# A change to a kernel

A Trainium2 kernel in raw Bass. Each change is traced through the code before it is run; then its result is given, and at the end why.

## The inputs

From the reference program:

~~~python
D_MODEL = 1024
BATCH = 1
SEQ = 512
DEPTH = 2
DEC_BATCH = 8
DEC_SEQ = 1
PAST_LEN = 4096
PAGE_SIZE = 128
N_MEM = 256
E_SSM = D_MODEL // 2
SSM_GROUP = 16
N_SSM_GROUPS = E_SSM // SSM_GROUP
SSM_STATE = 64
DT_MIN = 1e-3
DT_MAX = 1e-1
E_CONV = D_MODEL // 2
CONV_WIDTH = 31
E_XATT = D_MODEL // 2
N_XHEADS = 4
XHEAD_DIM = E_XATT // N_XHEADS
EPS = 1e-6
IN_SIZES = (E_SSM, E_SSM, 2 * E_CONV, E_CONV, E_XATT, E_XATT, D_MODEL, D_MODEL, D_MODEL)
IN_TOTAL = int(sum(IN_SIZES))
IN_SPLITS = [int(v) for v in np.cumsum(IN_SIZES)[:-1]]
kernel_name = "s5_conformer_memxattn_gated_hybrid_step"
~~~

The reference program's inputs, by name, type and shape:

~~~text
x_prompt: float32 [1, 512, 1024]
x_sample: float32 [8, 1, 1024]
mem_prompt: float32 [1, 256, 1024]
state_ssm_re: float32 [2, 8, 32, 64]
state_ssm_im: float32 [2, 8, 32, 64]
state_conv: float32 [2, 8, 30, 512]
cache_mem_k: float32 [2, 8, 256, 4, 128]
cache_mem_v: float32 [2, 8, 256, 4, 128]
norm_g: float32 [2, 1024]
w_in: float32 [2, 1024, 6656]
ssm_a_re: float32 [2, 32, 64]
ssm_a_im: float32 [2, 32, 64]
ssm_log_dt: float32 [2, 32]
ssm_b_re: float32 [2, 32, 64, 16]
ssm_b_im: float32 [2, 32, 64, 16]
ssm_c_re: float32 [2, 32, 16, 64]
ssm_c_im: float32 [2, 32, 16, 64]
ssm_d: float32 [2, 512]
w_glu: float32 [2, 512, 512]
b_glu: float32 [2, 512]
w_br_ssm: float32 [2, 512, 1024]
conv_w: float32 [2, 31, 512]
conv_b: float32 [2, 512]
conv_ln_g: float32 [2, 512]
conv_ln_b: float32 [2, 512]
w_br_conv: float32 [2, 512, 1024]
mem_norm_g: float32 [2, 1024]
w_k: float32 [2, 1024, 512]
w_v: float32 [2, 1024, 512]
w_br_xatt: float32 [2, 512, 1024]
w_out: float32 [2, 1024, 1024]
final_norm_g: float32 [1024]
~~~

## The kernel

This version passes the check below. Parts that the changes do not touch are left out, as marked.

~~~python
from contextlib import ExitStack
import concourse.bass as bass
from concourse import mybir
F32 = mybir.dt.float32
F32R = mybir.dt.float32r
ALU = mybir.AluOpType
ACT = mybir.ActivationFunctionType
AX = mybir.AxisListType
P = 128
D = 1024
SEQ = 512
LAYERS = 2
NB = 8
MEM = 256
KT = D // P
E = 512
ET = E // P
# ... lines 18 to 21 left out
T = 8
C = SEQ // T
TAPS = 31
HC = 4 * C + 4
EPS = 1e-6
SCALE = P ** -0.5
XC = NB + 1 + C
UC = NB + C + NB
YC = NB + C
UNITS = 60
# ... lines 32 to 36 left out
class Steps:
    def __init__(self, eng, sem):
        self.eng, self.sem, self.n = eng, sem, 0
    def run(self, ins, behind=0):
        self.n += 1
        ins.then_inc(self.sem, 1)
        if behind < self.n:
            self.eng.wait_ge(self.sem, self.n - behind)
# ... lines 45 to 47 left out
def build(nc, x_prompt, x_sample, mem_prompt, state_ssm_re, state_ssm_im, state_conv, cache_mem_k,
# ... lines 49 to 53 left out
    def sb(name, shape, dt=F32):
        return ctx.enter_context(nc.sbuf_tensor(name, shape, dt))
    def sem(name):
        return ctx.enter_context(nc.semaphore(name))
    with ctx:
# ... lines 59 to 67 left out
        sg = sb("sg", [P, 2, 2, HC])
# ... lines 69 to 71 left out
        vec = sb("vec", [P, 88])
        cw = sb("cw", [P, TAPS * ET])
# ... lines 74 to 81 left out
        v_s = sb("v_s", [P, ET, NB])
        v_last = sb("v_last", [P, ET, 32])
# ... lines 84 to 93 left out
        def at(base, off, limit, name, shape, dt=F32):
# ... lines 95 to 109 left out
        vx = at(v_at, 0, 10**6, "vx", [P, ET, 16, C + 4])
# ... lines 111 to 121 left out
        wt = zr("wt", 2048, [P, 2, QH, T * H])
# ... lines 123 to 128 left out
        kb = rr("kb", 0, [P, 4, 2, E])
        ktok = rr("ktok", 4096, [P, 2, E])
        ps = rr("ps", 4096, [32, MEM])
        pm = zr("pm", 5216, [P, 2, NB, 32])
        qrow = zr("qrow", 4608, [NB, E])
        qs = zr("qs", 5120, [P, HEADS, NB])
        qk = zr("qk", 5152, [P, 2, E])
        sK = zr("sK", 6176, [P, 2, NB * HEADS])
        vtok = rr("vtok", 5120, [P, 2, E])
        kT = rr("kT", 6144, [P, HEADS, MEM])
        pr = rr("pr", 7168, [P, 2, HEADS, MEM])
        oxs = rr("oxs", 7168, [32, E])
# ... lines 141 to 146 left out
        V = rr("V", 4608, [P, 2, QH, T + 1, H])
        Mt = rr("Mt", 6912, [P, G // 2, T * H])
        X = rr("X", 8960, [P, 2, QH, XC + NB])
        t1 = rr("t1", 10256, [P, QH * (T + 1) * H])
        t2 = rr("t2", 11408, [P, QH * (T + 1) * H])
        br = rr("br", 0, [P, 3, ET, 2, HC])
        cv = at(v_at, 0, 10**6, "cv", [P, ET, 2, 2, 2 * (C + 4) * 2])
        cs = rr("cs", 8320, [P, ET, NB, TAPS])
        cst = rr("cst", 9312, [P, NB, TAPS])
        crw = rr("crw", 9560, [120, 2, E])
        lst = rr("lst", 11624, [P, 2, HC])
        mj = rr("mj", 12144, [P, 2, HC])
        kt = at(wd_at, 0, 24 * P, "kt", [2 * H, QH, T * H])
        cacc = at(wd_at, 16 * P, 24 * P, "cacc", [P, 2, T, C])
        so = rr("so", 12664, [P, 4, P])
        nst = rr("nst", 11624, [32, E])
        nss = rr("nss", 12144, [NB, E])
# ... lines 164 to 167 left out
        acc_ps = [ctx.enter_context(nc.psum_tensor(f"acc{i}", [P, 2, 512], F32)) for i in range(2)]
        mp = ctx.enter_context(nc.psum_tensor("mp", [P, 4, 512], F32))
        u_dram = nc.dram_tensor("u_scratch", (E, 2, HC), F32).ap()
        y_dram = nc.dram_tensor("y_scratch", (E, 2, HC), F32).ap()
        k_dram = nc.dram_tensor("k_scratch", (G, H, T * H), F32).ap()
# ... lines 173 to 183 left out
        sm = {n: sem(n) for n in """
            x_in mem_in consts x_tr x_ev mem_sq mem_var mem_rt mem_nrm mem_tr mem_ev mem_out fin_sq fin_used
            fin_var fin_rt fin_y fin_tr fin_ev fin_out0 fin_out1 fin_out2 fin_out3 fin_out_s""".split()}
        entered = {e: sem(f"entered_{e}") for e in ("sp", "pe")}
        per = """
# ... lines 189 to 193 left out
            oxs_ev=1 oxT_tr=1 ox_done=1 u_ev=4 u_out=16 U_clear=1 U_in=192 val_ev=8 v_done=4 v_last_done=4
# ... lines 195 to 198 left out
            br_x_done=1 glu_sg=4 br_a_done=4 gate_sg=24 sg_free=32 m_done=8 x_sum=8 z_ev=1 acc_ready0=45
            acc_ready1=45 acc_free0=45 acc_free1=45 d_loaded0=272 d_loaded1=272""".split()
        per = {n: int(k) for n, k in (x.split("=") for x in per)}
        sm.update({n: sem(n) for n in per})
        acc_ready, acc_free, d_loaded = ([sm[f"{n}{i}"] for i in range(2)] for n in ("acc_ready", "acc_free", "d_loaded"))
# ... lines 204 to 222 stand in the diff
            return cv[:, i, 1, :, 0:HC]
        def g3(ap):
            return ap[:, :, :, 0:4 * C]
        block = ctx.enter_context(nc.Block())
        @block.sync
        def _(sp):
            xp = x_prompt[0].rearrange("(c i s) d -> s c i d", s=2, i=4)
            for s in range(2):
                sp.dma_start(xrow[s * C:(s + 1) * C, :, :], xp[s]).then_inc(sm["x_in"], 16)
# ... lines 232 to 236 left out
            def ring_load(src, slot, n):
                sp.wait_ge(w_staged_free, n + 1)
                sp.dma_start(w_st[:, slot, :].rearrange("p (k c) -> p k c", c=P), src).then_inc(w_loaded[slot], 16)
            with sp.Fori(0, LAYERS) as l:
# ... lines 241 to 245 left out
                def section(name, pairs, cols, first=0, src=win):
                    sp.sem_inc(entered["sp"], 1)
                    with sp.Fori(first, first + pairs) as it:
                        for k, col in enumerate(cols):
# ... lines 250 to 256 stand in the diff
                        (20, 4, conv_b[l].rearrange("(k p) -> k p", p=P)),
                        (24, 4, conv_ln_g[l].rearrange("(k p) -> k p", p=P)),
                        (28, 4, conv_ln_b[l].rearrange("(k p) -> k p", p=P)),
# ... lines 260 to 263 left out
                for r0, n, src in rows:
                    sp.dma_start(prow[r0:r0 + n, :], src).then_inc(sm["p_in"], 16)
                sp.dma_start(cwrow[:, :], conv_w[l].rearrange("k (i c) -> (k i) c", c=P)).then_inc(sm["p_in"], 16)
                sp.dma_start(drow[:, :], ssm_d[l].rearrange("(q x) -> q x", x=2 * H)).then_inc(sm["p_in"], 16)
                def kv_load(i):
                    src = (w_k, w_v)[i // 4][l].rearrange("(k p) c -> p k c", p=P)
                    if i >= 2:
                        if i - 2 == 3:
                            wait(sp, l, "acc_ready0", 1)
                        else:
                            wait(sp, l, "kv_used", i - 1 - (i > 5))
                    sp.dma_start(w_dir[:, i % 2, 0:2 * E].rearrange("p (k c) -> p k c", c=E),
                                 src[:, 2 * (i % 4):2 * (i % 4) + 2, :]).then_inc(d_loaded[i % 2], 16)
                kv_load(0)
                kv_load(1)
                for ri, src in enumerate((ssm_c_re, ssm_c_im)):
                    for half in range(2):
                        for e in range(2):
                            cv = src[l].rearrange("(f q e) h p -> f e q h p", e=2, f=2)[half, e]
                            sp.dma_start(crow[:, ri, half, e * S:(e + 1) * S], cv).then_inc(sm["c_in"], 16)
                for ri, src in enumerate((ssm_b_re, ssm_b_im)):
                    bv = src[l].rearrange("(q e) p h -> e p q h", e=2)
                    for e in range(2):
                        sp.dma_start(bT[e * S:(e + 1) * S, ri, :, :], bv[e]).then_inc(sm["b_in"], 16)
                for ri, src in enumerate((state_ssm_re, state_ssm_im)):
# ... lines 289 to 295 stand in the diff
                section("u", 2, straight(0))
                def cache_load(cache, b):
                    sp.dma_start(kb[:, b % 4, :, :], cache[l, b].rearrange("(m p) h d -> p m (h d)", p=P)).then_inc(sm[f"kb_in{b % 4}"], 16)
# ... lines 299 to 321 stand in the diff
                Ug = U[:, :, :, :].rearrange("p q e c -> p (q e) c")
                for t in range(T):
                    sp.dma_start(Ug[t * H:(t + 1) * H, :, NB:NB + C], ug[:, :, t // 4, (t % 4) * C:(t % 4 + 1) * C]).then_inc(sm["U_in"], 16)
                for a in range(2):
                    sp.dma_start(Ug[0:H, :, 4 * a:4 * a + 4], ug[:, :, a, 4 * C:HC]).then_inc(sm["U_in"], 16)
                    sp.dma_start(Ug[7 * H:P, :, YC + 4 * a:YC + 4 * a + 4], ug[:, :, a, 4 * C:HC]).then_inc(sm["U_in"], 16)
                def toeplitz(half):
# ... lines 329 to 337 left out
                    for s in range(T):
                        sp.dma_start(Mt[s * H:(s + 1) * H, :, s * H:], kg[:, :, 0:(T - s) * H]).then_inc(sm["m_in"], 16)
                toeplitz(0)
                section("za", 1, straight(E))
                toeplitz(1)
                section("za", 1, straight(E), first=1)
                section("zb", 1, straight(4 * E))
                sp.dma_start(conv_s[l, :, 0:TAPS - 2, :], state_conv[l, :, 1:TAPS - 1, :]).then_inc(sm["vo_out"], 16)
# ... lines 346 to 350 left out
                for t in range(T):
                    sp.dma_start(yg[:, :, t // 4, (t % 4) * C:(t % 4 + 1) * C], Ug[t * H:(t + 1) * H, :, NB:YC]).then_inc(sm["y_out"], 16)
                for a in range(2):
                    sp.dma_start(yg[:, :, a, 4 * C:HC], Ug[0:H, :, 4 * a:4 * a + 4]).then_inc(sm["y_out"], 16)
                wait(sp, l, "y_out", 160)
                sp.dma_start(u[:, :, :, :].rearrange("p i a c -> p i (a c)"), y_dram.rearrange("(i p) a c -> p i (a c)", p=P)).then_inc(sm["y_in"], 16)
                section("zb", 1, straight(4 * E), first=1)
                wait(sp, l, "acc_done", 4)
                for g in range(2):
                    sp.dma_start(w_dir[:, g, 0:2 * E].rearrange("p (k c) -> p k c", c=2 * P),
                                 w_glu[l].rearrange("(k p) c -> p k c", p=P)[:, :, g * 2 * P:(g + 1) * 2 * P]).then_inc(d_loaded[g], 16)
                branch_w = (w_br_ssm, w_br_conv, w_br_xatt)
                def branch_load(it, jj):
                    wait(sp, l, "acc_ready1", it * 6 + use["gates"] // 2 - 1 + jj)
# ... lines 365 to 368 left out
                def gate_load(it, m):
                    it, m = it + m // 6, m % 6
                    ring_load(win[:, :, bass.ds(7 * E + (m % 3) * D + (it * 2 + m // 3) * P, P)], m % 2,
                              l * UNITS + unit["gates"] + it * 6 + m)
# ... lines 373 to 381 left out
                sp.dma_start(conv_s[l, :, TAPS - 2, :], nss[:, :]).then_inc(sm["vo_out"], 16)
# ... lines 383 to 395 left out
                section("out", 4, straight(0), src=wo)
# ... lines 397 to 401 left out
            for i in range(4):
                sp.wait_ge(sm["fin_ev"], i + 1)
                for s in range(2):
                    sp.dma_start(yp[s, i], yrow[s * C:(s + 1) * C, i % 2, :]).then_inc(sm[f"fin_out{i}"], 16)
# ... lines 406 to 411 left out
        def _(pool):
# ... lines 413 to 415 left out
            pool.affine_select(out=ident[:, :], in_=ident[:, :], compare_op=ALU.not_equal, fill=1.0, base=0,
                               pattern=[[-1, P]], channel_multiplier=1).then_inc(sm["consts"], 1)
            pool.sem_inc(w_staged_free, 2)
            with pool.Fori(0, LAYERS) as l:
# ... lines 420 to 423 left out
                def pairs(name, first, count):
                    with pool.Fori(first, first + count) as it:
                        for k in range(2):
                            low(k, l * UNITS + unit[name] + it * 2 + k)
                def glu_v(i):
                    wait(pool, l, "val_ev", 2 * i + 2)
                    for a in range(2):
                        blk = vx[:, bass.ds(i, 1), 8 + 4 * a:12 + 4 * a, 4:4 + C].rearrange("p i b c -> p (i b) c")
                        pool.tensor_tensor(blk, blk, sg[:, i % 2, a, 0:4 * C].rearrange("p (b c) -> p b c", c=C), ALU.mult)
                    s = v_s[:, i, :].rearrange("p (a c) -> p a c", a=2)
# ... lines 434 to 450 stand in the diff
                pairs("out", 0, 4)
        @block.tensor
        def _(pe):
# ... lines 454 to 477 left out
            with pe.Fori(0, LAYERS) as l:
                pe.drain().then_inc(layer_left["pe"], 1)
                pe.wait_ge(layer_go, l + 1)
                def split_product(pair, use_n, slot, n, hi, lo):
                    pe.wait_ge(w_staged_free, n + 3)
                    wait(pe, l, f"acc_free{pair}", use_n + 1)
                    for k in range(KT):
                        for p, (w, x) in enumerate(((w_hi, hi), (w_lo, hi), (w_hi, lo))):
                            for a in range(2):
                                last = pe.matmul(acc_ps[pair][:, a, 0:HC], w[:, slot, k * P:(k + 1) * P], x[:, k, a, :],
                                                 start=(k == 0 and p == 0), stop=(k == KT - 1 and p == 2))
                    last.then_inc(acc_ready[pair], 1)
                def in_section(name, first, pairs):
                    pe.sem_inc(entered["pe"], 1)
                    with pe.Fori(first, first + pairs) as it:
                        for k in range(2):
                            split_product(k, it + use[name] // 2, k, l * UNITS + unit[name] + it * 2 + k, h_hi, h_lo)
# ... lines 495 to 503 left out
                transpose(mp[:, 2, P:P + TAPS * ET], cwrow[:, :], TAPS * ET)
# ... lines 505 to 515 left out
                for i in range(8):
                    wait(pe, l, f"d_loaded{i % 2}", 16 * (i // 2 + 1))
                    if i % 4 == 0:
                        wait(pe, l, f"acc_free{i // 4}", 1)
                    for kk in range(2):
                        k = 2 * (i % 4) + kk
                        for m in range(2):
                            last = pe.matmul(acc_ps[i // 4][:, m, :], memg[:, k, m * P:(m + 1) * P],
                                             w_dir[:, i % 2, kk * E:(kk + 1) * E], start=(k == 0), stop=(k == KT - 1))
# ... lines 525 to 529 left out
                wait(pe, l, "par_ev", 1)
                for hd in range(HEADS):
                    for m in range(2):
                        j = 2 * hd + m
# ... lines 534 to 539 stand in the diff
                        wait(pe, l, "q_ev", 4)
                        wait(pe, l, "kT_ev", 1)
                        wait(pe, l, "s0_ev", 1)
                        if i:
# ... lines 544 to 559 left out
                scores(0)
                wait(pe, l, "qs_done", 1)
                for hd in range(HEADS):
# ... lines 563 to 574 stand in the diff
                    wait(pe, l, "pT_ev", 3 if hd < 2 else 4)
                    if hd == 0:
                        wait(pe, l, "pT_ev", 4)
# ... lines 578 to 580 left out
                def spread(first):
                    for b in range(first, first + 4):
                        if b >= 4:
                            wait(pe, l, "kq_done", b - 3)
                        pe.matmul(mp[:, b % 4, :], ident[0:NB, b:b + 1].to_broadcast([NB, P]), qrow[:, :],
                                  start=True, stop=True).then_inc(sm["bc_done"], 1)
# ... lines 587 to 595 stand in the diff
                last.then_inc(sm["scs_done"], 1)
                in_section("zx", 0, 1)
                wait(pe, l, "ps_norm", 1)
# ... lines 599 to 629 left out
                def lag_matrices(f):
# ... lines 631 to 633 left out
                    for r in range(QH):
                        for ri in range(2):
                            last = pe.matmul(mp[0:2 * H, r // 4, (r % 4) * P:(r % 4 + 1) * P],
                                             bd[:, ri, f * QH + r, :, :].rearrange("p e h -> p (e h)"),
                                             V[:, ri, r, 0:T, :].rearrange("p t h -> p (t h)"),
                                             start=(ri == 0), stop=(ri == 1))
                    last.then_inc(sm["k_done"], 1)
                def outputs(f):
# ... lines 642 to 644 left out
                    for e in range(2):
                        for r in range(QH):
                            out = mp[:, 2 * e + r // 4, (r % 4) * YC:(r % 4 + 1) * YC]
                            pe.matmul(out, Mt[:, 2 * r + e, :], U[:, f * QH + r, e, 0:YC], start=True, stop=False)
                            for ri in range(2):
                                last = pe.matmul(out, V[e * S:(e + 1) * S, ri, r, 1:T + 1, :].rearrange("p t h -> p (t h)"),
                                                 X[e * S:(e + 1) * S, ri, r, 0:YC], start=False, stop=(ri == 1))
# ... lines 652 to 659 stand in the diff
                in_section("za", 0, 2)
                outputs(1)
                wait(pe, l, "y_ev", 8)
# ... lines 663 to 673 left out
                wait(pe, l, "v_last_done", 4)
                for i in range(ET):
                    last = transpose(mp[0:32, 3, i * P:(i + 1) * P], v_last[:, i, :], P)
                last.then_inc(sm["vs_tr"], 1)
                wait(pe, l, "sfin_ev", 1)
                for i in range(ET):
                    last = transpose(mp[0:NB, 0, i * P:(i + 1) * P], v_s[:, i, :], P)
                last.then_inc(sm["vs_tr"], 1)
                in_section("zb", 0, 1)
# ... lines 683 to 688 left out
                in_section("zb", 1, 1)
# ... lines 690 to 695 left out
                for g in range(2):
                    wait(pe, l, f"d_loaded{g}", 80)
                    for j in range(2):
                        wait(pe, l, f"acc_free{j}", use["glu"] // 2 + g + 1)
                        for k in range(ET):
                            for a in range(2):
                                last = pe.matmul(acc_ps[j][:, a, 0:HC], w_dir[:, g, k * 2 * P + j * P:k * 2 * P + (j + 1) * P],
# ... lines 703 to 705 left out
                with pe.Fori(0, 4) as it:
                    for jj in range(2):
                        for x in range(3):
                            m = jj * 3 + x
                            un = it * 6 + use["gates"] // 2 + m
                            split_product(0, un, m % 2, l * UNITS + unit["gates"] + it * 6 + m, h_hi, h_lo)
# ... lines 712 to 714 left out
                            wait(pe, l, "acc_free1", un + 1)
                            for k in range(ET):
                                for a in range(2):
                                    last = pe.matmul(acc_ps[1][:, a, 0:HC], w_dir[:, jj, (x * 4 + k) * P:(x * 4 + k + 1) * P],
# ... lines 719 to 722 left out
                with pe.Fori(0, 4) as it:
                    for k in range(2):
                        split_product(k, it + use["out"] // 2, k, l * UNITS + unit["out"] + it * 2 + k, m_hi, m_lo)
# ... lines 726 to 745 left out
        def _(act):
# ... lines 747 to 759 left out
            act.activation(xT[:, :, :, 4 * C:HC], mp[:, 0, 0:KT * NB].rearrange("p (k a c) -> p k a c", a=2, c=4), ACT.Copy).then_inc(sm["x_ev"], 1)
# ... lines 761 to 766 left out
            with act.Fori(0, LAYERS) as l:
                act.drain().then_inc(layer_left["act"], 1)
                act.wait_ge(layer_go, l + 1)
                def high(slot, loads):
                    act.wait_ge(w_loaded[slot], loads * 16)
                    act.copy(w_hi[:, slot, :], w_st[:, slot, :]).then_inc(w_hi_done, 1)
                def section(name, first, pairs, evac, bump=None):
                    with act.Fori(first, first + pairs) as it:
                        for k in range(2):
                            wait(act, l, f"acc_ready{k}", it + use[name] // 2 + 1)
                            high(k, l * (UNITS // 2) + unit[name] // 2 + it + 2)
                            evac(it, k)
                high(0, l * (UNITS // 2) + 1)
                high(1, l * (UNITS // 2) + 1)
# ... lines 781 to 786 left out
                for k in range(KT):
                    wait(act, l, "ht_done", k + 1)
                    act.copy(h_hi[:, k, :, :], ht[:, k % 2, :, :]).then_inc(sm["hhi_done"], 1)
                wait(act, l, "par_ev", 1)
                act.activation(tiny[:, 0, :], vec[:, 64:80], ACT.Exp).then_inc(sm["dt_exp"], 1)
# ... lines 792 to 794 left out
                wait(act, l, "acc_ready0", 1)
                act.copy(ktok[:, :, :], acc_ps[0][:, :, :]).then_inc(sm["kv_ev"], 1)
                wait(act, l, "kv_ev", 1)
                act.sem_inc(acc_free[0], 1)
                wait(act, l, "acc_ready1", 1)
                act.copy(vtok[:, :, :], acc_ps[1][:, :, :]).then_inc(sm["kv_ev"], 1)
                wait(act, l, "kv_ev", 2)
                act.sem_inc(acc_free[1], 1)
                wait(act, l, "kT_tr", 1)
                act.copy(kT[:, :, :].rearrange("p h m -> p (h m)"), mp[:, 2:4, :].rearrange("p b c -> p (b c)")).then_inc(sm["kT_ev"], 1)
                def tile(ap, i):
# ... lines 806 to 811 stand in the diff
                def exps(i):
                    wait(act, l, "nb_done", i + 1)
                    if i >= 2:
# ... lines 815 to 820 left out
                def keep_probabilities(i):
                    wait(act, l, "pT_tr", i + 1)
                    act.copy(pT[:, :, :, i * P:(i + 1) * P],
# ... lines 824 to 826 left out
                act.copy(qrow[:, :], mp[0:NB, 2, :]).then_inc(sm["qrow_ev"], 1)
                exps(0)
                exps(1)
                wait(act, l, "s0_ev", 1)
# ... lines 831 to 866 stand in the diff
                def to_z(x):
                    def evac(it, k):
                        act.activation(tile(z[:, x, :, :, :], it * 2 + k), acc_ps[k][:, :, 0:HC], ACT.Silu).then_inc(acc_free[k], 1)
                    return evac
                section("zx", 0, 1, to_z(2))
                wait(act, l, "pvs_done", NB)
                act.copy(oxs[:, :], mp[0:32, 2, :]).then_inc(sm["oxs_ev"], 1)
                def turned_inputs(f):
                    wait(act, l, "w_tr", f + 1)
                    for ri in range(2):
                        last = act.copy(wl[:, :, :, ri * S:(ri + 1) * S].rearrange("p q e s -> p (q e) s"),
                                        mp[:, 2 * ri:2 * ri + 2, :].rearrange("p b (x s) -> p (b x) s", s=S))
                    last.then_inc(sm["wl_ev"], 1)
                def gelu_outputs(f):
                    wait(act, l, "y_done", f + 1)
                    for e in range(2):
                        for b in range(2):
                            act.activation(U[:, f * QH + 4 * b:f * QH + 4 * b + 4, e, 0:YC],
# ... lines 885 to 892 stand in the diff
                section("za", 0, 2, to_z(0))
                gelu_outputs(1)
                section("zb", 0, 1, to_z(1))
# ... lines 896 to 898 left out
                section("zb", 1, 1, to_z(1))
                wait(act, l, "lvar_done", 1)
                act.activation(lst[:, :, :], lst[:, :, :], ACT.Sqrt).then_inc(sm["lrstd_done"], 1)
                wait(act, l, "acc_free1", use["glu"] // 2 + 1)
                act.sem_inc(sm["z_ev"], 1)
                for i in range(ET):
                    wait(act, l, f"acc_ready{i % 2}", use["glu"] // 2 + i // 2 + 1)
                    wait(act, l, "sg_free", 4 + i + 1)
                    act.activation(sg[:, i % 2, :, :], acc_ps[i % 2][:, :, 0:HC], ACT.Sigmoid,
                                   bias=vec[:, 16 + i:17 + i]).then_inc(sm["glu_sg"], 1)
                    wait(act, l, "glu_sg", i + 1)
                    act.sem_inc(acc_free[i % 2], 1)
                for i in range(ET):
                    wait(act, l, "ln_done", i + 1)
                    act.activation(acc(i), acc(i), ACT.Silu, bias=vec[:, 28 + i:29 + i]).then_inc(sm["ln_silu"], 1)
                with act.Fori(0, 4) as it:
                    for m in range(6):
                        wait(act, l, "acc_ready0", it * 6 + use["gates"] // 2 + m + 1)
                        high(m % 2, l * (UNITS // 2) + unit["gates"] // 2 + it * 3 + m // 2 + 2)
                        wait(act, l, "sg_free", it * 6 + 8 + m + 1)
                        act.activation(sg[:, m % 2, :, :], acc_ps[0][:, :, 0:HC], ACT.Sigmoid).then_inc(sm["gate_sg"], 1)
                        wait(act, l, "gate_sg", it * 6 + m + 1)
                        act.sem_inc(acc_free[0], 1)
                with act.Fori(0, 3) as it:
                    for k in range(2):
                        wait(act, l, f"acc_ready{k}", it + use["out"] // 2 + 1)
                        high(k, l * (UNITS // 2) + unit["out"] // 2 + it + 2)
# ... lines 926 to 932 left out
            for i in range(4):
# ... lines 934 to 936 left out
                act.copy(yrow[:, i % 2, :], mp[:, 2 * (i % 2):2 * (i % 2) + 2, :].rearrange("p b c -> p (b c)")).then_inc(sm["fin_ev"], 1)
            act.wait_ge(sm["fin_tr"], 5)
            act.copy(ysr[:, :], mp[0:NB, 0:2, :].rearrange("p b c -> p (b c)")).then_inc(sm["fin_ev"], 1)
        @block.vector
        def _(dve):
            steps = Steps(dve, dve_steps)
            run = steps.run
            def tt(out, a, b, op, behind=0):
                run(dve.tensor_tensor(out, a, b, op), behind)
            def ts(out, a, s1, s2, op0, op1, behind=0):
                run(dve.tensor_scalar(out, a, s1, s2, op0, op1), behind)
            def stt(out, a, s, b, op0, op1, behind=0):
                run(dve.scalar_tensor_tensor(out=out, in0=a, scalar=s, in1=b, op0=op0, op1=op1), behind)
            def cmul(dr, di, xr, xi, yr, yi, a, b):
# ... lines 951 to 955 left out
                tt(di, a, di, ALU.add)
                run(dve.tensor_copy(dr, b))
            dve.wait_ge(sm["mem_sq"], 1)
            ts(stat[:, 6:8], stat[:, 0:2], 1.0 / D, EPS, ALU.mult, ALU.add)
# ... lines 960 to 965 left out
            tt(eye2[:, :], ident[0:2 * H, 0:H], ident[0:2 * H, H:2 * H], ALU.add)
            steps.clear()
            for i in range(2):
                dve.sem_inc(acc_free[i], 1)
            dve.sem_inc(sm["sg_free"], 2)
            with dve.Fori(0, LAYERS) as l:
# ... lines 972 to 979 left out
                ts(rs[:, :, :], mp[:, 0:2, 0:HC], 1.0 / D, EPS, ALU.mult, ALU.add)
                dve.reciprocal(rs[:, :, :], rs[:, :, :]).then_inc(sm["var_done"], 1)
                wait(dve, l, "par_tr", 1)
                run(dve.tensor_copy(vec[:, :], mp[:, 2, 0:88]))
                run(dve.tensor_copy(cw[:, :], mp[:, 2, P:P + TAPS * ET]))
# ... lines 985 to 988 left out
                for k in range(KT):
                    run(dve.tensor_scalar(memg[:, k, :], memn[:, k, :], vec[:, 56 + k:57 + k], None, ALU.mult))
# ... lines 991 to 995 left out
                for k in range(KT):
                    if k >= 2:
                        h_low(k - 2)
                    stt(ht[:, k % 2, :, :], xT[:, k, :, :], vec[:, 48 + k:49 + k], rs[:, :, :], ALU.mult, ALU.mult)
# ... lines 1000 to 1006 left out
                are, aim = vec[:, 0:16], vec[:, 32:48]
# ... lines 1008 to 1010 left out
                ts(tiny[:, 4, :], tiny[:, 2, :], 1.0 / TWO_PI, ROUND, ALU.mult, ALU.add)
                run(dve.tensor_scalar(tiny[:, 4, :], tiny[:, 4, :], ROUND, None, ALU.subtract))
                stt(tiny[:, 5, :], tiny[:, 4, :], -PI2_HI, tiny[:, 2, :], ALU.mult, ALU.add)
                stt(tiny[:, 5, :], tiny[:, 4, :], -PI2_MID, tiny[:, 5, :], ALU.mult, ALU.add)
                stt(tiny[:, 5, :], tiny[:, 4, :], -PI2_LO, tiny[:, 5, :], ALU.mult, ALU.add)
                ts(tiny[:, 5, :], tiny[:, 5, :], PI_BELOW, -PI_BELOW, ALU.min, ALU.max)
                run(dve.tensor_scalar(tiny[:, 6, :], tiny[:, 5, :], -1.0, None, ALU.mult))
                tt(tiny[:, 6, :], tiny[:, 6, :], tiny[:, 5, :], ALU.min)
                run(dve.tensor_scalar(tiny[:, 6, :], tiny[:, 6, :], TWO_PI / 4, None, ALU.add))
# ... lines 1020 to 1027 left out
                tt(tiny[:, 5, :], tiny[:, 5, :], tiny[:, 6, :], ALU.add)
# ... lines 1029 to 1032 left out
                tt(tiny[:, 7, :], tiny[:, 7, :], tiny[:, 8, :], ALU.add)
# ... lines 1034 to 1043 left out
                run(dve.tensor_copy(lv[:, 0, :, :], pw[:, :, :, T]))
# ... lines 1045 to 1051 left out
                    run(dve.tensor_scalar(stat[:, 16 + 4 * i:20 + 4 * i], stat[:, 4 * i:4 * i + 4], -SCALE, None, ALU.mult))
                    dve.sem_inc(sm["nb_done"], 1)
                def probabilities(i):
                    wait(dve, l, "exp_done", i + 1)
# ... lines 1056 to 1061 stand in the diff
                scores_max(0)
# ... lines 1063 to 1068 stand in the diff
                ta, tb = (wtmp[:, i * 256:(i + 1) * 256].rearrange("p (q h) -> p q h", h=H) for i in range(2))
                cmul(bb[:, 0, :, :], bb[:, 1, :, :], bT[:, 0, :, :], bT[:, 1, :, :], bc[0], bc[1], ta, tb)
                run(dve.memset(bd[:, :, :, :, :], 0.0))
# ... lines 1072 to 1077 left out
                def input_matrices(f):
# ... lines 1079 to 1082 left out
                    p = [pw[:, i, qs, T - 1::-1].unsqueeze(3).to_broadcast([P, QH, T, H]) for i in range(2)]
                    b = [bb[:, i, qs, :].unsqueeze(2).to_broadcast([P, QH, T, H]) for i in range(2)]
                    ta = t1[:, 0:QH * T * H].rearrange("p (q s h) -> p q s h", q=QH, h=H)
                    tb = t2[:, 0:QH * T * H].rearrange("p (q s h) -> p q s h", q=QH, h=H)
                    tt(o[0], p[0], b[0], ALU.mult, behind=1)
                    tt(ta, p[1], b[1], ALU.mult, behind=2)
                    tt(o[1], p[0], b[1], ALU.mult, behind=1)
                    tt(tb, p[1], b[0], ALU.mult, behind=2)
                    tt(o[0], o[0], ta, ALU.subtract, behind=1)
                    tt(o[1], o[1], tb, ALU.add)
                    dve.sem_inc(sm["wt_done"], 1)
                def output_matrices(f):
# ... lines 1095 to 1097 left out
                    p = [pw[:, i, qs, :].unsqueeze(3).to_broadcast([P, QH, T + 1, H]) for i in range(2)]
                    c = [cT[:, i, qs, :].unsqueeze(2).to_broadcast([P, QH, T + 1, H]) for i in range(2)]
                    ta = t1[:, :].rearrange("p (q s h) -> p q s h", q=QH, h=H)
                    tb = t2[:, :].rearrange("p (q s h) -> p q s h", q=QH, h=H)
                    tt(V[:, 0], p[0], c[0], ALU.mult, behind=1)
                    tt(ta, p[1], c[1], ALU.mult, behind=2)
                    tt(V[:, 1], p[0], c[1], ALU.mult, behind=1)
                    tt(tb, p[1], c[0], ALU.mult, behind=2)
                    tt(V[:, 0], V[:, 0], ta, ALU.subtract, behind=1)
# ... lines 1107 to 1135 stand in the diff
                    tt(qk[:, :, :], kb[:, b % 4, :, :], mp[:, b % 4, :].unsqueeze(1).to_broadcast([P, 2, E]), ALU.mult)
                    run(dve.tensor_reduce(sK[:, :, b * HEADS:(b + 1) * HEADS], qk[:, :, :].rearrange("p m (h d) -> p m h d", h=HEADS),
                                          op=ALU.add, axis=AX.X))
# ... lines 1139 to 1144 left out
                run(dve.tensor_reduce(stat[0:32, 50:51], mp[0:32, 0, 0:MEM], op=ALU.max, axis=AX.X))
                run(dve.tensor_scalar(stat[0:32, 48:49], stat[0:32, 50:51], -SCALE, None, ALU.mult))
                dve.sem_inc(sm["nbs_done"], 1)
# ... lines 1148 to 1161 stand in the diff
                    run(dve.tensor_copy(q[:, hd, :, 4 * C:HC],
                                        mp[:, 3, hd * 32:(hd + 1) * 32].rearrange("p (a b h) -> p a b h", h=HEADS, a=2)[:, :, :, hd]))
                dve.sem_inc(sm["ox_done"], 1)
# ... lines 1165 to 1181 left out
                def scan(f):
                    qs = slice(f * QH, (f + 1) * QH)
                    def level(k, first, n):
                        d = 1 << k
                        dst = X[:, :, :, NB + 1 + first:XC:2 * d]
                        src = X[:, :, :, NB + 1 + first - d:XC - d:2 * d]
# ... lines 1188 to 1190 left out
                        for ri in range(2):
                            ar = lv[:, k, 0, qs].unsqueeze(2).to_broadcast([P, QH, n])
                            ai = lv[:, k, 1, qs].unsqueeze(2).to_broadcast([P, QH, n])
                            tt(ta[:, ri], src[:, ri], ar, ALU.mult, behind=2 * ri + 1)
                            tt(tb[:, ri], src[:, ri], ai, ALU.mult, behind=1)
                        tt(dst, dst, ta, ALU.add)
                        tt(dst[:, 0], dst[:, 0], tb[:, 1], ALU.subtract, behind=1)
                        tt(dst[:, 1], dst[:, 1], tb[:, 0], ALU.add)
                    for k in range(6):
                        level(k, (2 << k) - 1, C >> (k + 1))
                    for k in range(4, -1, -1):
                        level(k, (3 << k) - 1, (C >> (k + 1)) - 1)
# ... lines 1203 to 1208 left out
                    for i, (x, y, op) in enumerate(((0, 1, ALU.subtract), (1, 0, ALU.add))):
# ... lines 1210 to 1212 left out
                        tt(o[i], o[i], X[:, i, :, XC:], ALU.add)
                def keep_lags(f):
# ... lines 1215 to 1222 left out
                    tt(kt[:, :, 0:H], kt[:, :, 0:H], ta, ALU.add)
                    dve.sem_inc(sm["k_ev"], 1)
                keep_lags(0)
                convolution(2, 1)
# ... lines 1227 to 1229 left out
                convolution(3, 0)
# ... lines 1231 to 1235 left out
                convolution(3, 1)
# ... lines 1237 to 1241 left out
                for r in range(2):
                    run(dve.tensor_copy(cs[:, :, 4 * r:4 * r + 4, 0:TAPS - 1],
# ... lines 1244 to 1261 left out
                for i in range(ET):
                    if i == 0:
                        wait(dve, l, "acc_free1", use["za"] // 2 + 1)
# ... lines 1265 to 1277 left out
                for i in range(ET):
                    wait(dve, l, "glu_sg", i + 1)
                    tt(br[:, 0, i, :, :], u[:, i, :, :], sg[:, i % 2, :, :], ALU.mult)
                    dve.sem_inc(sm["sg_free"], 1)
# ... lines 1282 to 1288 left out
                with dve.Fori(0, 4) as it:
                    inner = Steps(dve, loop_steps)
                    for jj in range(2):
                        for x in range(3):
                            m = jj * 3 + x
                            wait(dve, l, "acc_ready1", it * 6 + use["gates"] // 2 + m + 1)
                            wait(dve, l, "gate_sg", it * 6 + m + 1)
                            inner.run(dve.tensor_tensor((mj if x == 0 else tj)[:, :, :], acc_ps[1][:, :, 0:HC], sg[:, m % 2, :, :], ALU.mult))
                            dve.sem_inc(acc_free[1], 1)
                            dve.sem_inc(sm["sg_free"], 1)
# ... lines 1299 to 1306 left out
                with dve.Fori(0, 4) as it:
                    inner = Steps(dve, loop_steps)
                    for k in range(2):
                        wait(dve, l, f"acc_ready{k}", it + use["out"] // 2 + 1)
                        xj = xT[:, bass.ds(it * 2 + k, 1), :, :].rearrange("p j a c -> p (j a) c")
                        inner.run(dve.tensor_tensor(xj, acc_ps[k][:, :, 0:HC], xj, ALU.add))
                        dve.sem_inc(acc_free[k], 1)
# ... lines 1314 to 1346 left out
~~~

## The check

Each version is built for the chip and then run in the instruction-level simulator with its race detector on. The run must end, and the outputs must be finite and agree with the reference within bounds. A version can fail by a data race, a semaphore race, a deadlock, NaN or inf, wrong values, a read of memory that it has not written, or a refusal by the build. The simulator fills memory that was never written with NaN and refuses most reads of bytes that still belong to an earlier tile.

## Change 1, to the kernel above

~~~diff
--- before.py
+++ after.py
@@ -204,19 +204,18 @@
         def wait(eng, l, name, value):
             eng.wait_ge(sm[name], l * per[name] + value)
         use, n = {}, 0
-        for name, k in (("kv", 2), ("q", 4), ("u", 4), ("v", 6), ("zx", 2), ("v3", 2), ("zx1", 2), ("za", 4), ("zb", 4),
+        for name, k in (("kv", 2), ("v", 4), ("q", 4), ("u", 4), ("vb", 4), ("zx", 4), ("za", 4), ("zb", 4),
                         ("glu", 4), ("gates", 48), ("out", 8)):
             use[name] = n
             n += k
         unit, n = {}, 0
-        for name, k in (("q", 4), ("u", 4), ("v", 6), ("zx", 2), ("v3", 2), ("zx1", 2), ("za", 4), ("zb", 4), ("gates", 24),
+        for name, k in (("v", 4), ("q", 4), ("u", 4), ("vb", 4), ("zx", 4), ("za", 4), ("zb", 4), ("gates", 24),
                         ("out", 8)):
             unit[name] = n
             n += k
         assert n == UNITS
         for d in (use, unit):
-            d["v3"] -= 6
-            d["zx1"] -= 2
+            d["vb"] -= 4
         def acc(i):
             return cv[:, i, 0, :, 0:HC]
         def lsq(i):
@@ -250,7 +249,8 @@
                             ring_load(src[:, :, bass.ds(col(it), P)], k, l * UNITS + unit[name] + it * 2 + k)
                 def straight(c0):
                     return [lambda it, k=k: (it * 2 + k) * P + c0 for k in range(2)]
-                section("q", 1, straight(5 * E))
+                v_cols = [lambda it: 3 * E + it * P, lambda it: 2 * E + it * P]
+                section("v", 1, v_cols)
                 sp.dma_start(memn[:, :, :].rearrange("p k m -> p (k m)"), m_dram).then_inc(sm["mg_in"], 16)
                 rows = ((0, 16, ssm_a_re[l].rearrange("(q e) p -> q (e p)", e=2)),
                         (16, 4, b_glu[l].rearrange("(k p) -> k p", p=P)),
@@ -289,7 +289,8 @@
                     sp.dma_start(srow[:, ri, :], src[l].rearrange("b (q e) p -> (b q) (e p)", e=2)).then_inc(sm["s_in"], 16)
                 for i in range(2, 8):
                     kv_load(i)
-                section("q", 1, straight(5 * E), first=1)
+                section("v", 1, v_cols, first=1)
+                section("q", 2, straight(5 * E))
                 wait(sp, l, "kv_ev", 2)
                 sp.dma_start(mem_k_p[l, 0].rearrange("(m p) h d -> p m (h d)", p=P), ktok[:, :, :]).then_inc(sm["kv_out"], 16)
                 sp.dma_start(mem_v_p[l, 0].rearrange("(m p) h d -> p m (h d)", p=P), vtok[:, :, :]).then_inc(sm["kv_out"], 16)
@@ -299,23 +300,21 @@
                 wait(sp, l, "acc_ready1", 1)
                 for b in range(4):
                     cache_load(cache_mem_k, b)
-                v_cols = [lambda it: 3 * E + it * P, lambda it: 2 * E + it * P]
-                section("v", 2, v_cols)
                 wait(sp, l, "u_ev", 4)
                 sp.dma_start(u_dram.rearrange("(i p) a c -> p i (a c)", p=P), u[:, :, :, :].rearrange("p i a c -> p i (a c)")).then_inc(sm["u_out"], 16)
-                section("v", 1, v_cols, first=2)
+                section("vb", 1, v_cols, first=2)
                 for b in range(4, NB):
                     wait(sp, l, "kq_done", b - 3)
                     cache_load(cache_mem_k, b)
-                section("zx", 1, straight(6 * E))
+                section("vb", 1, v_cols, first=3)
                 for b in range(4):
                     wait(sp, l, "kq_done", b + 5)
                     cache_load(cache_mem_v, b)
-                section("v3", 1, v_cols, first=3)
+                section("zx", 1, straight(6 * E))
                 for b in range(4, NB):
                     wait(sp, l, "pvs_done", b - 3)
                     cache_load(cache_mem_v, b)
-                section("zx1", 1, straight(6 * E), first=1)
+                section("zx", 1, straight(6 * E), first=1)
                 wait(sp, l, "u_out", 16)
                 wait(sp, l, "U_clear", 1)
                 ug = u_dram.rearrange("(g h) a c -> h g a c", h=H)
@@ -434,17 +433,17 @@
                     pool.tensor_tensor(s, s, sg[:, i % 2, :, 4 * C:HC], ALU.mult).then_inc(sm["v_done"], 1)
                     wait(pool, l, "v_done", i + 1)
                     pool.sem_inc(sm["sg_free"], 1)
-                pairs("q", 0, 2)
-                pairs("u", 0, 2)
                 pairs("v", 0, 2)
                 glu_v(0)
-                pairs("v", 2, 1)
+                pairs("q", 0, 1)
                 glu_v(1)
+                pairs("q", 1, 1)
+                pairs("u", 0, 2)
+                pairs("vb", 2, 2)
+                glu_v(2)
                 pairs("zx", 0, 1)
-                glu_v(2)
-                pairs("v3", 3, 1)
-                pairs("zx1", 1, 1)
                 glu_v(3)
+                pairs("zx", 1, 1)
                 pairs("za", 0, 2)
                 pairs("zb", 0, 2)
                 pairs("gates", 0, 12)
@@ -534,6 +533,7 @@
                         last = transpose(mp[:, 2 + j // 4, (j % 4) * P:(j % 4 + 1) * P], ktok[:, m, hd * P:(hd + 1) * P], P)
                 last.then_inc(sm["kT_tr"], 1)
                 wait(pe, l, "h_done", 1)
+                in_section("v", 0, 2)
                 in_section("q", 0, 2)
                 def scores(i):
                     if i < 2:
@@ -563,12 +563,12 @@
                     last = transpose(mp[0:NB, 2, hd * P:(hd + 1) * P], qs[:, hd, :], P)
                 last.then_inc(sm["qrow_tr"], 1)
                 scores(1)
-                in_section("u", 0, 2)
+                in_section("u", 0, 1)
                 turn_probabilities(0)
                 turn_probabilities(1)
                 scores(2)
                 scores(3)
-                in_section("v", 0, 1)
+                in_section("u", 1, 1)
                 turn_probabilities(2)
                 turn_probabilities(3)
                 for hd in range(HEADS):
@@ -587,9 +587,9 @@
                 wait(pe, l, "pv_ev", 1)
                 pe.sem_inc(entered["pe"], 1)
                 spread(0)
-                in_section("v", 1, 1)
+                in_section("vb", 2, 1)
                 spread(4)
-                in_section("v", 2, 1)
+                in_section("vb", 3, 1)
                 wait(pe, l, "kq_done", NB)
                 for m in range(2):
                     last = transpose(mp[0:32, 0, m * P:(m + 1) * P], sK[:, m, :], P)
@@ -652,8 +652,7 @@
                     last.then_inc(sm["y_done"], 1)
                 lag_matrices(0)
                 state_inputs(0)
-                in_section("v3", 3, 1)
-                in_section("zx1", 1, 1)
+                in_section("zx", 1, 1)
                 outputs(0)
                 state_inputs(1)
                 lag_matrices(1)
@@ -806,6 +805,24 @@
                     return ap[:, bass.ds(i, 1), :, :].rearrange("p i a c -> p (i a) c")
                 def to_q(it, k):
                     act.copy(tile(q, it * 2 + k), acc_ps[k][:, :, 0:HC]).then_inc(acc_free[k], 1)
+                def to_v(i):
+                    name = "v" if i < 2 else "vb"
+                    base = l * (UNITS // 2) + unit[name] // 2 + i + 2
+                    wait(act, l, "acc_ready0", use[name] // 2 + i + 1)
+                    high(0, base)
+                    wait(act, l, "sg_free", i + 1)
+                    act.activation(sg[:, i % 2, :, :], acc_ps[0][:, :, 0:HC], ACT.Sigmoid).then_inc(sm["val_ev"], 1)
+                    wait(act, l, "val_ev", 2 * i + 1)
+                    act.sem_inc(acc_free[0], 1)
+                    wait(act, l, "acc_ready1", use[name] // 2 + i + 1)
+                    high(1, base)
+                    for a in range(2):
+                        act.copy(vx[:, i, 8 + 4 * a:12 + 4 * a, 4:4 + C], acc_ps[1][:, a, 0:4 * C].rearrange("p (b c) -> p b c", c=C))
+                    act.copy(v_s[:, i, :].rearrange("p (a c) -> p a c", a=2), acc_ps[1][:, :, 4 * C:HC]).then_inc(sm["val_ev"], 1)
+                    wait(act, l, "val_ev", 2 * i + 2)
+                    act.sem_inc(acc_free[1], 1)
+                to_v(0)
+                to_v(1)
                 section("q", 0, 2, to_q)
                 wait(act, l, "acc_free1", use["u"] // 2 + 1)
                 act.sem_inc(sm["q_ev"], 4)
@@ -831,36 +848,20 @@
                 wait(act, l, "par_ev", 1)
                 def to_u(it, k):
                     act.copy(tile(u, it * 2 + k), acc_ps[k][:, :, 0:HC]).then_inc(acc_free[k], 1)
-                section("u", 0, 2, to_u)
-                wait(act, l, "acc_free1", use["v"] // 2 + 1)
-                act.sem_inc(sm["u_ev"], 4)
+                section("u", 0, 1, to_u)
                 keep_probabilities(0)
                 keep_probabilities(1)
                 exps(2)
                 exps(3)
-                def to_v(i):
-                    name = "v" if i < 3 else "v3"
-                    base = l * (UNITS // 2) + unit[name] // 2 + i + 2
-                    wait(act, l, "acc_ready0", use[name] // 2 + i + 1)
-                    high(0, base)
-                    wait(act, l, "sg_free", i + 1)
-                    act.activation(sg[:, i % 2, :, :], acc_ps[0][:, :, 0:HC], ACT.Sigmoid).then_inc(sm["val_ev"], 1)
-                    wait(act, l, "val_ev", 2 * i + 1)
-                    act.sem_inc(acc_free[0], 1)
-                    wait(act, l, "acc_ready1", use[name] // 2 + i + 1)
-                    high(1, base)
-                    for a in range(2):
-                        act.copy(vx[:, i, 8 + 4 * a:12 + 4 * a, 4:4 + C], acc_ps[1][:, a, 0:4 * C].rearrange("p (b c) -> p b c", c=C))
-                    act.copy(v_s[:, i, :].rearrange("p (a c) -> p a c", a=2), acc_ps[1][:, :, 4 * C:HC]).then_inc(sm["val_ev"], 1)
-                    wait(act, l, "val_ev", 2 * i + 2)
-                    act.sem_inc(acc_free[1], 1)
-                to_v(0)
+                section("u", 1, 1, to_u)
+                wait(act, l, "acc_free1", use["u"] // 2 + 3)
+                act.sem_inc(sm["u_ev"], 4)
                 keep_probabilities(2)
                 keep_probabilities(3)
                 wait(act, l, "pv_done", 1)
                 act.copy(g3(q), mp[:, :, :].rearrange("p h (a c) -> p h a c", a=2)).then_inc(sm["pv_ev"], 1)
-                to_v(1)
                 to_v(2)
+                to_v(3)
                 wait(act, l, "nbs_done", 1)
                 act.activation(ps[:, :], mp[0:32, 0, 0:MEM], ACT.Exp, bias=stat[0:32, 48:49], scale=SCALE,
                                accum_out=stat[0:32, 49:50]).then_inc(sm["exps_done"], 1)
@@ -885,8 +886,7 @@
                                            mp[:, 2 * e + b, 0:4 * YC].rearrange("p (q c) -> p q c", c=YC),
                                            ACT.Gelu_apprx_tanh).then_inc(sm["y_ev"], 1)
                 turned_inputs(0)
-                to_v(3)
-                section("zx1", 1, 1, to_z(2))
+                section("zx", 1, 1, to_z(2))
                 gelu_outputs(0)
                 turned_inputs(1)
                 wait(act, l, "k_free", 2)
@@ -1056,6 +1056,30 @@
                     run(dve.reciprocal(stat[:, 52:56], stat[:, 32 + 4 * i:36 + 4 * i]))
                     tt(pr[:, i % 2, :, :], pr[:, i % 2, :, :], stat[:, 52:56].unsqueeze(2).to_broadcast([P, HEADS, MEM]), ALU.mult)
                     dve.sem_inc(sm["p_norm"], 1)
+                taps = cw[:, :].rearrange("p (k i) -> p i k", i=ET)
+                def convolution(i, part):
+                    if part == 0:
+                        wait(dve, l, "v_done", i + 1)
+                        run(dve.tensor_copy(v_last[:, i, :].rearrange("p (c t) -> p c t", t=T), vx[:, i, 8:16, C:C + 4].rearrange("p t c -> p c t")))
+                        dve.sem_inc(sm["v_last_done"], 1)
+                        run(dve.memset(vx[:, i, :, 0:4], 0.0))
+                        run(dve.tensor_copy(vx[:, i, 0:8, 4:], vx[:, i, 8:16, 3:3 + C]))
+                    for k in (range(TAPS // 2) if part == 0 else range(TAPS // 2, TAPS)):
+                        src = vx[:, i, 8 - k % 8:16 - k % 8, 4 - k // 8:4 - k // 8 + C]
+                        w = taps[:, i, TAPS - 1 - k:TAPS - k]
+                        o = cacc[:, k % 2, :, :]
+                        if k == 0:
+                            ts(o, src, w, vec[:, 20 + i:21 + i], ALU.mult, ALU.add, behind=1)
+                        elif k == 1:
+                            run(dve.tensor_scalar(o, src, w, None, ALU.mult), behind=1)
+                        else:
+                            stt(o, src, w, o, ALU.mult, ALU.add, behind=1 if k % (TAPS // 2) < TAPS // 2 - 1 and k < TAPS - 1 else 0)
+                    if part == 1:
+                        even, odd = (cacc[:, x, :, :].rearrange("p (a b) c -> p a (b c)", a=2) for x in range(2))
+                        tt(cv[:, i, 0, :, 0:4 * C], even, odd, ALU.add)
+                convolution(0, 0)
+                convolution(0, 1)
+                convolution(1, 0)
                 wait(dve, l, "q_ev", 4)
                 run(dve.tensor_copy(qs[:, :, :].rearrange("p h (a b) -> p h a b", a=2), q[:, :, :, 4 * C:HC]))
                 dve.sem_inc(sm["qs_done"], 1)
@@ -1063,6 +1087,7 @@
                 scores_max(1)
                 probabilities(0)
                 probabilities(1)
+                convolution(1, 1)
                 wait(dve, l, "b_in", 64)
                 bc = [tiny[:, 9 + i, :].unsqueeze(2).to_broadcast([P, Q, H]) for i in range(2)]
                 wtmp = wt[:, :, :, :].rearrange("p a q s -> p (a q s)")
@@ -1107,29 +1132,6 @@
                     stt(V[:, 1].rearrange("p q s h -> p (q s h)"), V[:, 1].rearrange("p q s h -> p (q s h)"), -1.0, t2[:, :],
                         ALU.mult, ALU.subtract)
                     dve.sem_inc(sm["V_done"], 1)
-                taps = cw[:, :].rearrange("p (k i) -> p i k", i=ET)
-                def convolution(i, part):
-                    if part == 0:
-                        wait(dve, l, "v_done", i + 1)
-                        run(dve.tensor_copy(v_last[:, i, :].rearrange("p (c t) -> p c t", t=T), vx[:, i, 8:16, C:C + 4].rearrange("p t c -> p c t")))
-                        dve.sem_inc(sm["v_last_done"], 1)
-                        run(dve.memset(vx[:, i, :, 0:4], 0.0))
-                        run(dve.tensor_copy(vx[:, i, 0:8, 4:], vx[:, i, 8:16, 3:3 + C]))
-                    for k in (range(TAPS // 2) if part == 0 else range(TAPS // 2, TAPS)):
-                        src = vx[:, i, 8 - k % 8:16 - k % 8, 4 - k // 8:4 - k // 8 + C]
-                        w = taps[:, i, TAPS - 1 - k:TAPS - k]
-                        o = cacc[:, k % 2, :, :]
-                        if k == 0:
-                            ts(o, src, w, vec[:, 20 + i:21 + i], ALU.mult, ALU.add, behind=1)
-                        elif k == 1:
-                            run(dve.tensor_scalar(o, src, w, None, ALU.mult), behind=1)
-                        else:
-                            stt(o, src, w, o, ALU.mult, ALU.add, behind=1 if k % (TAPS // 2) < TAPS // 2 - 1 and k < TAPS - 1 else 0)
-                    if part == 1:
-                        even, odd = (cacc[:, x, :, :].rearrange("p (a b) c -> p a (b c)", a=2) for x in range(2))
-                        tt(cv[:, i, 0, :, 0:4 * C], even, odd, ALU.add)
-                convolution(0, 0)
-                convolution(0, 1)
                 for b in range(NB):
                     wait(dve, l, f"kb_in{b % 4}", 16 * (b // 4 + 1))
                     wait(dve, l, "bc_done", b + 1)
@@ -1148,14 +1150,12 @@
                 wait(dve, l, "exps_done", 1)
                 run(dve.reciprocal(stat[0:32, 51:52], stat[0:32, 49:50]))
                 dve.tensor_scalar(ps[:, :], ps[:, :], stat[0:32, 51:52], None, ALU.mult).then_inc(sm["ps_norm"], 1)
-                convolution(1, 0)
                 wait(dve, l, "psT_tr", 1)
                 for m in range(2):
                     for hd in range(HEADS):
                         run(dve.tensor_copy(pm[:, m, :, :].rearrange("p b c -> p (b c)")[:, hd:hd + 7 * 36 + 1:36],
                                             mp[:, 3, m * 32 + hd:(m + 1) * 32:HEADS]))
                 dve.sem_inc(sm["pm_ev"], 1)
-                convolution(1, 1)
                 convolution(2, 0)
                 wait(dve, l, "oxT_tr", 1)
                 for hd in range(HEADS):
~~~

### Trace

**Step 1: hunks in order.**
- H1: the `use` and `unit` tables become v, q, u, vb, zx; `vb` is offset by -4.
- H2, H3 (SP): `v_cols` moves up. Sections v0, v1, then `section("q", 2)` replace the split q sections.
- H4 (SP): `section("v", 2)` leaves its place before `wait(sp, l, "u_ev", 4)`. vb2, vb3, zx0, zx1 follow among the cache loads.
- H5 (Pool): `pairs` and `glu_v` are reordered; touches `w_lo`, vx, v_s, sg, `v_done`, `sg_free`.
- H6 to H9 (PE): v comes before q; u is split around the scores; vb2 and vb3 sit by the spreads; zx1 sits before `outputs(0)`.
- H10 to H12 (ACT): `to_v(0)` and `to_v(1)` come before q; u is split; `u_ev` is raised after u1; `to_v(2)` and `to_v(3)` come later.
- H13 to H16 (DVE): `convolution` moves up. (0,0), (0,1), (1,0) come before `q_ev`, and (1,1) after `probabilities(1)`. Touches cacc, cv, vx, v_last.

**Step 2: tables (H1).** Units: v 0, q 4, u 8, vb 12-4=8, zx 16, za 20, zb 24, gates 28, out 52; the sum is 60, as `assert n == UNITS` wants. With `it`=2, vb gives unit 8+4=12, the right one. Uses: kv 0, v 2, q 6, u 10, vb 14-4=10, zx 18, za 22, zb 26, glu 30, gates 34, out 82, ending at 90, or 45 per accumulator, which matches `acc_ready0=45`. The tables hold.

**Step 3: accumulator counts.** For v0, PE waits `acc_free` ≥ 1+0+1 = 2: one initial increment and one from kv. For vb2, `use_n` = 5+2 = 7, after kv, v0, v1, q0, q1, u0, u1, so the threshold 8 is exact. The wait before `q_ev` is 10//2+1 = 6: initial, kv, v0, v1, q0, q1. The wait before `u_ev` is 5+3 = 8, adding u0 and u1. These thresholds are consistent.

**Step 4: does cacc now collide with the kv weights?** The branch product reads `w_dir[:, jj, (x * 4 + k) * P...]` up to 12P columns, and the limit for aliases is 24P, so slot 1 spans 12P to 24P. `kv_load` fills 12P to 20P of it for odd i, while cacc is 16P to 24P, a real overlap. `convolution(0, 0)` waits `v_done` 1, which follows `val_ev` 2, which follows `acc_ready1` of v0. PE issues v0 after all eight kv rounds, and the Trainium skill's TensorE page says matmuls start and complete in program order. Every kv load was awaited through `d_loaded` before being read. That chain orders the overlap.

**Step 5: other early writes by convolution.** `taps` is defined before its first call, `cw` and `vec` were copied earlier on DVE, and vx[0] and vx[1] are awaited by `v_done`. Between the halves of convolution 1, only cacc must survive; nothing printed writes it there. What shares `v_at` apart from cv lies partly in lines left out, so no verdict rests on that.

**Step 6: sg and Pool.** `to_v(0)` and `to_v(1)` need `sg_free` 1 and 2, met by DVE's initial 2. `to_v(2)` needs 3, from `glu_v(0)`; `to_v(3)` needs 4, from `glu_v(1)`. Pool does the lows for v0 and v1, then `glu_v(0)`, then q0, `glu_v(1)`. The high for q0 is made in `to_v(1)`, so no cycle arises there.

**Step 7: the weight ring between SP and ACT.** ACT always makes the next pair's high inside the current pair's evacuation. Per slot, the needed loads in layer 0 are: initial 1 (v0); `to_v(0)` base 0+0+2 = 2 (v1); `to_v(1)` 3 (q0); q with `it`=0: 2+0+2 = 4 (q1); q with `it`=1: 5 (u0); u with `it`=0: 4+0+2 = 6 (u1); u with `it`=1: 4+1+2 = 7 (vb2). So `section("u", 1, 1, to_u)` executes `act.wait_ge(w_loaded[slot], loads * 16)` with 7*16 = 112 for each slot.

**Step 8: when does SP issue the seventh load?** In SP's order, the loads per slot are v0 (1), v1 (2), `section("q", 2)` (4), `section("u", 2)` (6). Then come `wait(sp, l, "acc_ready1", 1)`, four cache loads, `wait(sp, l, "u_ev", 4)`, the u_dram store, and only then `section("vb", 1, v_cols, first=2)`, which is load 7. Before the wait, `w_loaded` can reach only 6*16 = 96.

**Step 9: who raises `u_ev`?** ACT does, in `act.sem_inc(sm["u_ev"], 4)`, printed after `section("u", 1, 1, to_u)` and after the wait for `acc_free1`. Within that section, k=0 first waits `acc_ready0`, then calls `high(0, 7)`, and only afterwards `evac`. ACT thus stops at `w_loaded[0]` ≥ 112 holding 96, with `u_ev` still 0. SP stops at `u_ev` ≥ 4 and cannot issue the load.

**Step 10: can another line break the circle?** `ring_load` runs in the section body and in the gate loads; the latter come far later on SP. The 60 units are consumed in order, and a stray load would break every later index, so the lines left out before `section` cannot supply vb2 early. `per` lists `u_ev=4`, exactly ACT's one increment of 4. The replaced order had `section("v", 2, v_cols)` before the `u_ev` wait: the load that u1's evacuation needed was issued first. That property went away with the move. Layer 0 offers no leftover counts.

**Step 11: what stalls with it.** Pool's low for vb2 waits on the high that never happens, and PE reaches u1 and goes on until it needs ACT's copies of probabilities 2 and 3, or vb2. DVE later starves on PE. Nothing in these chains feeds SP or ACT.

**Step 12: remaining reorderings.** PE's u0, turn 0 and 1, scores 2 and 3, u1, turn 2 and 3 match ACT's u0, keep 0 and 1, exps 2 and 3, u1, keep 2 and 3. Later zx0 and zx1 match on SP, Pool, PE and ACT. The cache-v loads wait for `kq_done` and `pvs_done` as before.

**Step 13: weighing.** The cacc overlap closes on PE order and `v_done`. The circle between SP's `u_ev` wait and ACT's wait for vb2's weights is independent of timing and falls in layer 0. The forecast is a deadlock: ACT waits for 112 on `w_loaded[0]`, SP for `u_ev`.

Verdict before the run: it deadlocks (chance of passing: 3 in 100).

### Result

The version deadlocked.

~~~text
DeadlockException: Deadlock detected!
simulate(): machine quiescent with 10 timeline(s) still parked — deadlock:
  Core 0: ACT waits for SP, SP waits for ACT.
  The program has branches, so an instruction said to be still to come may never run.
  Core 0: ACT is stuck at I-4237 (TensorCopy, kernel.py:771): w_loaded0 (Sem100) is 96 and must be >= 112. SP I-151 (DMACopy, kernel.py:238) adds 16 on each pass of its loop, and SP is stuck in that loop at I-419; 18 more instructions would add to it.
  Core 0: SP is stuck at I-419 (DMACopy, kernel.py:304): u_ev (Sem194) is 0 and must be >= 4. ACT I-4248 (EventSemaphore, just before kernel.py:840) would add 4, but comes 8 instructions after I-4237, where ACT is stuck.
  Core 0: DVE is stuck at I-5243 (TensorTensor, kernel.py:945): bc_done (Sem182) is 0 and must be >= 1. PE I-2141 (Matmult, kernel.py:585) would add 1, but comes 10 instructions after I-2127, where PE is stuck; 7 more instructions would add to it.
  Core 0: PE is stuck at I-2127 (EventSemaphore, just before kernel.py:579): pT_ev (Sem172) is 2 and must be >= 3. ACT I-4205 (TensorCopy, kernel.py:840) adds 1 on each 
~~~

## Trying a fix

Steps 8 and 9 found this fault: ACT stops at `w_loaded0` 96 of 112, inside `high`, and SP at `u_ev` 0 of 4. Load 7, the vb2 pair, must be issued before SP's `u_ev` wait, where `section("v", 2, v_cols)` stood before.

~~~diff
--- before.py
+++ after.py
@@ -301,7 +301,7 @@
                 for b in range(4):
                     cache_load(cache_mem_k, b)
+                section("vb", 1, v_cols, first=2)
                 wait(sp, l, "u_ev", 4)
                 sp.dma_start(u_dram.rearrange("(i p) a c -> p i (a c)", p=P), u[:, :, :, :].rearrange("p i a c -> p i (a c)")).then_inc(sm["u_out"], 16)
-                section("vb", 1, v_cols, first=2)
                 for b in range(4, NB):
                     wait(sp, l, "kq_done", b - 3)
~~~

Load 7 now precedes the `u_ev` wait, so u1's evacuation finds 112 and raises `u_ev`. Unit order and counts stay. The next loads hold: vb3 waits for `kq_done` 4, fed by `spread(0)`; zx0 for `kq_done` 8, fed by `spread(4)` before vb3; zx1 for `pvs_done` 4, which PE likely reaches without ACT's zx0 evacuation. Left-out PE lines and tiles sharing `v_at` with vx[3] remain the risk. A pass is expected. Chance of passing: 82 in 100.

The patched version passed the check.

The run confirms that the cycle is gone and that the counts hold in both layers. It shows no deadlock at zx1 either, whose wait the forecast left at "likely" because PE lines are left out; the patched version was not run on a chip. The patch cures the fault and keeps the change. SP's store to `u_dram` now comes after the vb2 loads.

## Why change 1 failed

The code's rule: ACT stages the next pair's weights inside the current pair's evacuation, before `evac`, so the next pair's load must be issued before SP waits for anything that this evacuation leads to. In the earlier kernel `section("v", 2, v_cols)` stood before the `u_ev` wait and protected it.

A chip would hang too (not run there): each engine has its own instruction stream, and the Trainium skill's page on hangs lists an unsatisfiable set of semaphore waits as a cause.

The trace in hindsight. One remark in step 5 is too narrow, with no part in the failure: besides cacc, `convolution(1, 1)` also reads vx[1] and cw again, so those must survive between the halves too. Steps 7 to 9 decided it, and the message bears them out, as it does the stalls of PE and DVE in step 11. Step 4 took the stride of `w_dir` from its uses, as its shape is left out, and step 10 inferred what left-out SP lines cannot hold; the message supports the latter. Step 12 compared the order of zx0 and zx1 but did not count the tenth load, which zx0's evacuation needs and which stands in SP's code after its `pvs_done` waits. The patched version keeps that order and passes, so those waits are met without zx0's evacuation.

To carry over. When loads in a prefetching weight ring are reordered, count for each evacuation the next pair's load it waits for, and check that the loading engine issues it before any wait whose count depends, directly or through other engines, on what follows the wait for that load.
